# A change to a kernel

A Trainium2 kernel in raw Bass. Each change is traced through the code before it is run; then its result is given, and at the end why.

## The inputs

From the reference program:

~~~python
D_MODEL = 1024
BATCH = 1
SEQ = 256
DEPTH = 1
DEC_BATCH = 8
DEC_SEQ = 1
PAST_LEN = 1024
PAGE_SIZE = 128
CONV_WIDTH = D_MODEL // 4
CONV_K = 3
ATTN_HEAD_DIM = 64
ATTN_HEADS = (D_MODEL - CONV_WIDTH) // ATTN_HEAD_DIM
ATTN_WIDTH = ATTN_HEADS * ATTN_HEAD_DIM
D_MIX = CONV_WIDTH + ATTN_WIDTH
D_IN_PROJ = 3 * CONV_WIDTH + 3 * ATTN_WIDTH
DILATED_PATTERNS = ((128, 1), (512, 4), (2048, 16))
WINDOW_MAX = max(w for w, _ in DILATED_PATTERNS)
ATTN_SCALE = 1.0 / math.sqrt(ATTN_HEAD_DIM)
N_BUCKETS = 32
MAX_DISTANCE = WINDOW_MAX
MEM_TOKENS = 256
MEM_HEADS = 4
MEM_HEAD_DIM = D_MODEL // MEM_HEADS
MEM_WIDTH = MEM_HEADS * MEM_HEAD_DIM
MEM_SCALE = 1.0 / math.sqrt(MEM_HEAD_DIM)
N_EXPERTS = 32
TOP_K = 4
D_FF = D_MODEL
SWIGLU_LIMIT = 7.0
SWIGLU_ALPHA = 1.702
EXPERT_BLOCK = 128
LN_EPS = 1e-5
DEEPNORM_ALPHA = (2 * DEPTH) ** 0.25
DEEPNORM_BETA = (8 * DEPTH) ** -0.25
NEG_INF = -1e30
kernel_name = 'hymba_conv_dilated_attn_moe_decoder_step'
~~~

The reference program's inputs, by name, type and shape:

~~~text
x_prompt: float32 [1, 256, 1024]
x_sample: float32 [8, 1, 1024]
mem_prompt: float32 [1, 256, 1024]
cache_win_k: float32 [1, 8, 1024, 12, 64]
cache_win_v: float32 [1, 8, 1024, 12, 64]
state_conv: float32 [1, 8, 2, 256]
cache_mem_k: float32 [1, 8, 256, 4, 256]
cache_mem_v: float32 [1, 8, 256, 4, 256]
rel_bias_table: float32 [32, 12]
w_in: float32 [1, 1024, 3072]
w_conv: float32 [1, 3, 256]
w_out: float32 [1, 1024, 1024]
ln1_g: float32 [1, 1024]
ln1_b: float32 [1, 1024]
w_mem_q: float32 [1, 1024, 1024]
w_mem_k: float32 [1, 1024, 1024]
w_mem_v: float32 [1, 1024, 1024]
w_mem_o: float32 [1, 1024, 1024]
ln2_g: float32 [1, 1024]
ln2_b: float32 [1, 1024]
w_router: float32 [1, 1024, 32]
b_router: float32 [1, 32]
w_gate_up: float32 [1, 32, 1024, 2048]
b_gate_up: float32 [1, 32, 2048]
w_down: float32 [1, 32, 1024, 1024]
b_down: float32 [1, 32, 1024]
ln3_g: float32 [1, 1024]
ln3_b: float32 [1, 1024]
~~~

## The kernel

This version passes the check below. Parts that the changes do not touch are left out, as marked.

~~~python
import math
from contextlib import ExitStack
import numpy as np
import concourse.bass as bass
from concourse import mybir
F32 = mybir.dt.float32
BF16 = mybir.dt.bfloat16
I32 = mybir.dt.int32
ALU = mybir.AluOpType
ACT = mybir.ActivationFunctionType
AX = mybir.AxisListType
P = 128
D = 1024
DC = D // P
NP_ = 256
NS = 8
T = NP_ + NS
TCH = [(0, P), (P, P), (2 * P, NS)]
CW = 256
H = 12
E = 64
AW = H * E
HP = H // 2
NPROJ = 3 * CW + 3 * AW
MH = 4
MT = 256
NX = 32
TOPK = 4
SLOTS = 64
EPS = 1e-5
ALPHA = 2 ** 0.25
PAST = 1024
PATTERNS = ((128, 1), (512, 4), (2048, 16))
NEG = -1e30
RING = 12
ROWB = (4, 6, 0)
LASTB = (6, 2, 0)
LORDER = (1, 0, 2)
BY_DVE = 5
BY_ACT = (5, 6)
GB0, GC0, HH0, Q0, K0, V0 = 0, 2, 4, 6, 12, 18
def reach(d):
    return sum(1 for w, s in PATTERNS if 0 <= d <= w and d % s == 0)
def bucket(d):
    half = 16
    if d < half:
        return d
    f = np.log(np.float32(d) / np.float32(half)) / np.float32(math.log(2048 / half)) * np.float32(half)
    return min(half + int(f), 31)
def sample_positions():
    pos = [p for p in range(PAST) if reach(PAST - p)]
    return pos
def constants():
# ... lines 54 to 56 left out
    parts["iota"] = np.tile(np.arange(1, SLOTS + 1), (P, 2))
# ... lines 58 to 61 left out
    def column(d):
        c = np.zeros(P)
        c[bucket(max(d, 0))] = 1
        c[32] = math.log(reach(d)) if reach(d) else NEG
        return c
# ... lines 67 to 69 left out
    parts["limit"] = np.tile(np.arange(1, 5) * SLOTS, (P, 1))
# ... lines 71 to 75 left out
CONST, CONST_AT = constants()
NCONST = CONST.shape[1]
def stream():
    s = [("xp", 0), ("mp", 0)] + [("win", i) for i in range(12)]
    for i in range(4):
        s += [("qb", i), ("wk", 2 * i), ("wk", 2 * i + 1), ("wmv", i)]
    s += [("wmk", i) for i in range(4)] + [("wv", b) for b in range(NS)]
    s += [("wout", i) for i in range(4)] + [("wmq", i) for i in range(4)]
    for i in range(4):
        s += [("mqb", i), ("mk", 2 * i), ("mk", 2 * i + 1)]
    s += [("mv", b) for b in range(NS)] + [("wmo", i) for i in range(4)]
    return s
STREAM = stream()
AT = {key: n for n, key in enumerate(STREAM)}
NPRE = len(STREAM)
FILL = {1: 0, 2: 1, 4: 2, 5: 3, 7: 4, 8: 5, 10: 6, 11: 7}
PER_EXPERT = 12
ESLOTS = 16
ROUND = 4 * PER_EXPERT
def decoder_layer(nc, x_prompt, x_sample, mem_prompt, cache_win_k, cache_win_v, state_conv, cache_mem_k,
# ... lines 96 to 99 left out
    with ctx:
        def sem(name):
            return ctx.enter_context(nc.semaphore(name))
        ring = ctx.enter_context(nc.sbuf_tensor("ring", [P, RING, 2048], F32))
        ARENA = 28600
        arena = ctx.enter_context(nc.sbuf_tensor("arena", [P, ARENA], F32))
        nswi = ctx.enter_context(nc.sbuf_tensor("nswi", [1, 4], I32))
        ps = ctx.enter_context(nc.psum_tensor("ps", [P, 8, 512], F32))
        psf = ps[:, :, :].rearrange("p b n -> p (b n)")
        scratch_bias = nc.dram_tensor("scratch_bias", [H, P, 384], F32, kind="Internal").ap()
        scratch_q = nc.dram_tensor("scratch_q", [NS, AW], F32, kind="Internal").ap()
        scratch_mq = nc.dram_tensor("scratch_mq", [NS, D], F32, kind="Internal").ap()
        scratch_self = nc.dram_tensor("scratch_self", [NS, H], F32, kind="Internal").ap()
        top = [0]
        def region(n):
            a = top[0]
            top[0] += n
            assert top[0] <= ARENA, top[0]
            return a
        def view(a, *dims):
            n = int(np.prod(dims))
            v = arena[:, a:a + n]
            if len(dims) == 2:
                return v.rearrange("p (a b) -> p a b", a=dims[0])
            if len(dims) == 3:
                return v.rearrange("p (a b c) -> p a b c", a=dims[0], b=dims[1])
            return v
        a_const = region(NCONST)
        cst = view(a_const, NCONST)
        def con(name):
            a, n = CONST_AT[name]
            return cst[:, a:a + n]
        ident = con("ident")
        a_small = region(700)
        small = view(a_small, 700)
        cut = [0]
        def tiny(n):
            a = cut[0]
            cut[0] += n
            assert cut[0] <= 700
            return small[:, a:a + n]
        a_xT = region(DC * T)
        xT = view(a_xT, DC, T)
        a_xh = region(3 * D)
        xh = view(a_xh, 3, D)
# ... lines 145 to 157 left out
        bias = view(a_bias, H, 256)
# ... lines 159 to 179 left out
        gcol = [tiny(DC) for _ in range(2)]
        bcol = [tiny(DC) for _ in range(2)]
        mx, nm, sm, rs = (tiny(4).rearrange("p (a b) -> p a b", a=2) for _ in range(4))
        ssm = tiny(8)
        stats = tiny(36).rearrange("p (t n) -> p t n", t=3)
        mv = tiny(6).rearrange("p (t n) -> p t n", t=3)
        rstd = tiny(6).rearrange("p (t n) -> p t n", t=3)
        tab = tiny(H)
        tab8 = tiny(NS * H)
        bsm = tiny(2 * H).rearrange("p (c h) -> p c h", c=2)
        brc = tiny(1)
        bself = tiny(1)
        sself = tiny(1)
        dself = tiny(H)
        a_low = a_small + cut[0]
        tiny(P)
        beforeb, onesb = (arena[:, a_low + 64 * i:a_low + 64 * i + 64].bitcast(BF16) for i in range(2))
        m0 = a_proj
        xTe = view(m0, DC, P)
# ... lines 199 to 218 left out
        assert m2 + 804 + T + 2 * D <= a_bias + D
        extra = [view(a, 2048) for a in (a_memT, a_memv, a_lg, a_bias + D)]
        yo = view(a_memT, 3, D)
        landed = [sem(f"landed{s}") for s in range(RING)]
        landed_extra = [sem(f"landed_extra{i}") for i in range(4)]
        s_const = sem("s_const")
        s_par = sem("s_par")
        s_late = sem("s_late")
        s_g3 = sem("s_g3")
        s_stored = sem("s_stored")
        s_yst = sem("s_yst")
        s_kvst = sem("s_kvst")
        s_mst = sem("s_mst")
        s_zero = sem("s_zero")
        s_xT = sem("s_xT")
        s_xT_out = sem("s_xT_out")
# ... lines 235 to 280 left out
        s_ln = sem("s_ln")
        s_var = sem("s_var")
        s_sq = sem("s_sq")
        s_xh = sem("s_xh")
        s_lt = sem("s_lt")
        s_lt_out = sem("s_lt_out")
        s_lt_odd = sem("s_lt_odd")
# ... lines 288 to 296 left out
        dve_own = sem("dve_own")
# ... lines 298 to 321 left out
        def loads(n):
            return {"wk": 3, "wv": 3, "qb": 0, "mqb": 0}.get(STREAM[n][0], 1)
        def landed_at(n):
            return 16 * sum(loads(m) for m in range(n % RING, n + 1, RING))
        LBASE = [16 * sum(loads(m) for m in range(s, NPRE, RING)) for s in range(RING)]
        def arrived(eng, key):
            n = AT[key]
            if key[0] in ("qb", "mqb"):
                if key[0] == "qb":
                    eng.wait_ge(s_spread, 16 * (key[1] + 1))
                else:
                    eng.wait_ge(s_mq[key[1]], 16)
                return
            eng.wait_ge(landed[n % RING], landed_at(n))
        def slot(key):
            return ring[:, AT[key] % RING, :]
        def quarters(key):
            return slot(key).rearrange("p (k n) -> p k n", k=4)
        def halves(key):
            return slot(key).rearrange("p (k n) -> p k n", k=2)
        DENSE = ["win"] * 6 + ["wmv"] * 2 + ["wmk"] * 2 + ["wout"] * 2 + ["wmq"] * 2 + ["wmo"] * 2
        GROUP0 = {w: DENSE.index(w) for w in ("win", "wmv", "wmk", "wout", "wmq", "wmo")}
        TILE0 = {"win": 0, "wmv": 24, "wmk": 28, "wout": 32, "wmq": 40, "wmo": 48}
        def reader_done(eng, n):
# ... lines 346 to 360 left out
            elif what == "mqb":
                if 2 * i < BY_DVE:
                    eng.wait_ge(s_kr2, min(2 * i + 2, BY_DVE))
                if 2 * i + 1 >= BY_DVE:
                    eng.wait_ge(s_kq, NS + 2 * i + 2 - BY_DVE)
            elif what == "mk":
                if i in BY_ACT:
                    eng.wait_ge(s_ka, BY_ACT.index(i) + 1)
                else:
                    eng.wait_ge(s_kr2, min(i, BY_DVE) + 1)
            else:
                eng.wait_ge(s_sav, i // 4 + 1 + (2 if what == "mv" else 0))
        def expert_slot(m):
            m %= ESLOTS
            return extra[m] if m < 4 else ring[:, (NPRE + m - 4) % RING, :]
        def expert_landed(m):
            m %= ESLOTS
            return landed_extra[m] if m < 4 else landed[(NPRE + m - 4) % RING]
        def item_arrived(eng, r, m):
            base = 0 if m % ESLOTS < 4 else LBASE[(NPRE + m % ESLOTS - 4) % RING]
            eng.wait_ge(expert_landed(m), 48 * r + (16 * (m // ESLOTS) + 16 + base))
        gate_rows = w_gate_up[0]
        down_rows = w_down[0]
        pos = sample_positions()
        assert pos == list(range(0, 512, 16)) + list(range(512, 896, 4)) + list(range(896, PAST))
        block = ctx.enter_context(nc.Block())
        @block.sync
        def _(sp):
            sp.dma_start(ring[:, 0, :].rearrange("p (k n) -> p k n", k=2),
                         x_prompt[0].rearrange("(k p) n -> p k n", p=P)).then_inc(landed[0], 16)
            sp.dma_start(cst, const).then_inc(s_const, 16)
            sp.dma_start(xh[0:NS, 2, :], x_sample.rearrange("b s d -> (b s) d")).then_inc(s_const, 16)
            sp.dma_start(tab[0:NX, :], rel_bias_table).then_inc(s_const, 16)
            sp.dma_start(xh[0:2 * NS, 0, 0:CW], state_conv[0].rearrange("b k c -> (b k) c")).then_inc(s_const, 16)
            for n, (what, i) in enumerate(STREAM):
                if n == 0 or what in ("qb", "mqb"):
                    continue
                if n >= RING:
                    reader_done(sp, n - RING)
                done = landed[n % RING]
                two = ring[:, n % RING, :].rearrange("p (k n) -> p k n", k=2)
                if what == "mp":
                    sp.dma_start(two, mem_prompt[0].rearrange("(k p) n -> p k n", p=P)).then_inc(done, 16)
# ... lines 404 to 419 left out
            def item_load(e0, m):
                e, i = e0 + m // PER_EXPERT, m % PER_EXPERT
                dst, done = expert_slot(m), expert_landed(m)
                if i < 8:
                    src = gate_rows[bass.ds(e, 1), i * P:(i + 1) * P, :].rearrange("a p n -> (a p) n")
                    sp.dma_start(dst, src).then_inc(done, 16)
                else:
                    src = down_rows[bass.ds(e, 1), (i - 8) * 2 * P:(i - 7) * 2 * P, :].rearrange(
                        "a (k p) n -> p (a k) n", p=P)
                    sp.dma_start(dst.rearrange("p (k n) -> p k n", k=2), src).then_inc(done, 16)
            def item_read(k0, m):
                k, i = k0 + m // PER_EXPERT, m % PER_EXPERT
                if i < 7:
                    sp.wait_ge(e_wu, 7 * k + (i + 1))
                elif i == 7:
                    sp.wait_ge(e_gu, k + 1)
                elif i < 11:
                    sp.wait_ge(e_du, 3 * k + (i - 7))
                else:
                    sp.wait_ge(e_dn, k + 1)
            def round_loads(e0, before):
                for m in range(ROUND):
                    if m < ESLOTS:
                        item_read(before, m + ROUND - ESLOTS)
                    else:
                        item_read(before + 4, m - ESLOTS)
                    item_load(e0, m)
            sp.wait_ge(s_sc, H + MH)
            item_load(0, 0)
            sp.wait_ge(s_av, H + MH)
            sp.wait_ge(s_mst, 32)
            item_load(0, 1)
# ... lines 452 to 480 left out
            sp.wait_ge(s_mst, 16 * 2)
        @block.gpsimd
        def _(pool):
            nc.gpsimd.memset(tab[NX:NX + 1, :], 1.0).then_inc(s_zero, 1)
            pool.wait_ge(s_zero, 1)
            nc.gpsimd.memset(bgu, 0.0).then_inc(s_zero, 1)
            pool.wait_ge(s_const, 64)
            pool.wait_ge(s_zero, 2)
            nc.gpsimd.tensor_copy(tab8[0:NX + 1, :].rearrange("p (b h) -> p b h", b=NS),
                                  tab[0:NX + 1, :].unsqueeze(1).broadcast_to((NX + 1, NS, H))).then_inc(s_zero, 1)
            pool.dma_start(bgu[0:NX, :], b_gate_up[0]).then_inc(s_par, 16)
            with nc.allow_non_contiguous_dma(reason="columns of small parameters"):
                for k in range(3):
                    pool.dma_start(wc[:, k, :], w_conv[0, k].rearrange("(c p) -> p c", p=P)).then_inc(s_par, 16)
                for g, b, gc, bc in ((ln1_g, ln1_b, gcol[0], bcol[0]), (ln2_g, ln2_b, gcol[1], bcol[1])):
                    pool.dma_start(gc, g[0].rearrange("(c p) -> p c", p=P)).then_inc(s_par, 16)
                    pool.dma_start(bc, b[0].rearrange("(c p) -> p c", p=P)).then_inc(s_par, 16)
# ... lines 498 to 501 left out
            pool.wait_ge(s_bscr, 16)
            pool.dma_start(bias, bass.AP(scratch_bias.tensor, P - 1, [[383, P], [P * 384, H], [1, 256]])).then_inc(
                s_bias, 16)
            def spread(kind, src, width, i, done):
                n = AT[(kind, i)]
                reader_done(pool, n - RING)
                dst = ring[:, n % RING, 0:2 * width].rearrange("p (b n) -> p b n", b=2)
                pool.dma_start(dst, src[2 * i:2 * i + 2].unsqueeze(0).broadcast_to((P, 2, width))).then_inc(
                    done, 16)
            def products(kq, kk, width, b):
                arrived(pool, (kq, b // 2))
                arrived(pool, (kk, b))
                q = slot((kq, b // 2))[:, (b % 2) * width:(b % 2 + 1) * width]
                k = halves((kk, b))[:, :, 0:width]
                nc.gpsimd.tensor_tensor(k, k, q.unsqueeze(1).broadcast_to((P, 2, width)), ALU.mult).then_inc(
                    s_kq, 1)
# ... lines 518 to 562 left out
            pool.wait_ge(s_g3, 32)
            pool.wait_ge(s_xh, 7)
            nc.gpsimd.tensor_tensor(y1, y1, g3[:, 0, :], ALU.mult).then_inc(s_y1, 1)
            pool.wait_ge(s_y1, 1)
            nc.gpsimd.tensor_tensor(y1, y1, g3[:, 1, :], ALU.add).then_inc(s_y1, 1)
        @block.scalar
        def _(act):
            for c in range(DC):
                act.wait_ge(s_xT, c + 1)
                nc.scalar.copy(xT[:, c, :], ps[:, c % 4, 0:T]).then_inc(s_xT_out, 1)
            def dense_out(n, dst, width, scale=1.0):
                act.wait_ge(s_dn, n + 1)
                nc.scalar.activation(dst, ps[:, n % 4, 0:width], ACT.Copy, scale=scale).then_inc(s_dn_out, 1)
            for n in range(24):
                dense_out(n, proj[:, n, :], T, 0.125 if Q0 <= n < K0 else 1.0)
            def expo(h, wide_):
                act.wait_ge(s_nm, h + 1)
                b = h % 2
                parts = ((0, 256), (256, 512)) if wide_ else ((0, 128), (128, 384))
                for c, (a, z) in enumerate(parts):
                    src = ps[:, 4 + b, a:z] if wide_ else lg[:, b, a:z]
                    nc.scalar.activation(lg[:, b, a:z], src, ACT.Exp, bias=nm[:, b, c:c + 1],
                                         accum_out=sm[:, b, c:c + 1]).then_inc(s_ex, 1)
            def pt_out(h, n):
                act.wait_ge(s_pt, h + 1)
                if h >= 2:
                    act.wait_ge(s_av, h - 1)
                nc.scalar.copy(pt[:, h % 2, 0:n], ps[:, 6, 0:n]).then_inc(s_pt_out, 1)
            def av_out(h):
                act.wait_ge(s_av, h + 1)
                r = E * (h % 2)
                nc.scalar.copy(mixT[r:r + E, 2 + h // 2, 0:NP_], ps[r:r + E, 7, 0:NP_]).then_inc(s_av_out, 1)
# ... lines 595 to 608 left out
            def sample_exp(k, n, own_score):
                act.wait_ge(s_snm, k + 1)
                nc.scalar.activation(es[0:n, 0:256], ps[0:n, 4, 0:256], ACT.Exp, bias=ssm[0:n, 2:3],
                                     accum_out=ssm[0:n, 3:4]).then_inc(s_sex, 1)
                if own_score:
                    nc.scalar.activation(es[0:n, 256:257], ssm[0:n, 0:1], ACT.Exp,
                                         bias=ssm[0:n, 2:3]).then_inc(s_sex, 1)
            def sample_av_out(k, width):
                for g in range(2):
                    act.wait_ge(s_sav, 2 * k + g + 1)
                    nc.scalar.copy(avs[:, g, 0:width], psf[:, 2048 + 1024 * g:2048 + 1024 * g + width]).then_inc(
                        s_sav_out, 1)
            def layer_norm(k):
                for t, (_, n) in enumerate(TCH):
                    act.wait_ge(s_var, 3 * k + t + 1)
                    nc.scalar.activation(rstd[0:n, t, 0:1], rstd[0:n, t, 0:1], ACT.Sqrt).then_inc(s_sq, 1)
                    act.wait_ge(s_mr, 3 * k + t + 1)
                    nc.scalar.activation(xh[0:n, t, :], psf[0:n, 512 * ROWB[t]:512 * ROWB[t] + D], ACT.Identity,
                                         bias=mv[0:n, t, 1:2], scale=rstd[0:n, t, 1:2]).then_inc(s_xh, 1)
                for c in range(0, DC, 2):
                    act.wait_ge(s_lt, DC * k + c + 1)
                    nc.scalar.activation(xT[:, c, :], ps[:, c % 4, 0:T], ACT.Identity, bias=bcol[k][:, c:c + 1],
                                         scale=gcol[k][:, c:c + 1]).then_inc(s_lt_out, 1)
            def last_layer_norm():
                for i, t in enumerate(LORDER):
                    n = TCH[t][1]
                    act.wait_ge(s_var, 6 + i + 1)
                    nc.scalar.activation(rstd[0:n, t, 0:1], rstd[0:n, t, 0:1], ACT.Sqrt).then_inc(s_sq, 1)
                    if i == 0:
                        act.wait_ge(s_mr, 6 + 1)
                        nc.scalar.activation(yo[0:n, t, :], psf[0:n, 512 * LASTB[t]:512 * LASTB[t] + D],
                                             ACT.Identity, bias=mv[0:n, t, 1:2], scale=rstd[0:n, t, 1:2]).then_inc(
                                                 s_xh, 1)
            def key_sum(b):
                act.wait_ge(s_kq, NS + b - BY_DVE + 1)
                for c in range(2):
                    for h in range(MH):
                        v = halves(("mk", b))[:, c, MT * h:MT * h + MT]
                        to = (c * NS + b) * MH + h
                        ins = nc.scalar.activation(v, v, ACT.Copy, accum_out=ssc[:, to:to + 1])
                ins.then_inc(s_ka, 1)
            sample_exp(0, NS * H, True)
            sample_av_out(0, AW)
            act.wait_ge(s_par, 16 * 9)
            act.wait_ge(s_mst, 32)
            layer_norm(0)
            for n in range(40, 48):
                dense_out(n, mqT[:, n - 40, :], T, 1.0 / 16)
            for h in range(H, H + MH + 2):
                if h < H + MH:
                    expo(h, True)
                if H + 1 <= h <= H + MH:
                    pt_out(h - 1, 512)
                if h >= H + 2:
                    act.wait_ge(s_av, h - 1)
                    j = h - 2 - H
                    nc.scalar.copy(mixT[:, 2 * j:2 * j + 2, 0:NP_],
                                   ps[:, 7, :].rearrange("p (c n) -> p c n", c=2)).then_inc(s_av_out, 1)
                if h == H + MH:
                    key_sum(BY_ACT[0])
            key_sum(BY_ACT[1])
            sample_exp(1, NS * MH, False)
            sample_av_out(1, D)
            layer_norm(1)
            for t, (_, n) in enumerate(TCH):
                act.wait_ge(s_x2, t + 1)
                b = (4, 6, 2)[t]
                nc.scalar.copy(xh[0:n, t, :], psf[0:n, 512 * b:512 * b + D]).then_inc(s_x2_out, 1)
            act.wait_ge(s_rt_out, 3)
            nc.scalar.activation(rex, rex, ACT.Exp).then_inc(s_gex, 1)
# ... lines 679 to 699 left out
            with act.Fori(0, pairs_but_one) as it:
                pair(it)
            pair(pairs_but_one, last=True)
            last_layer_norm()
        @block.vector
        def _(dve):
            own = [0]
            def link(ins):
                own[0] += 1
                ins.then_inc(dve_own, 1)
                dve.wait_ge(dve_own, own[0])
            dve.wait_ge(s_const, 64)
            for c in range(DC):
                dve.wait_ge(s_mT, c + 1)
                nc.vector.tensor_copy(memT[:, c, :], ps[:, 4 + c % 4, 0:MT]).then_inc(s_mT_out, 1)
            nc.vector.tensor_copy(beforeb, con("before")).then_inc(s_low, 1)
            nc.vector.tensor_copy(onesb, con("ones")).then_inc(s_low, 1)
            dve.wait_ge(s_bt, 1)
            nc.vector.tensor_copy(lg[0:H, 0, 0:384], ps[0:H, 4, 0:384]).then_inc(s_bt_out, 1)
# ... lines 719 to 739 left out
            def rows_out(k, dst, n, width):
                b = (4, 4, 6, 4, 6, 4, 6)[k] if k < 7 else 4
                dve.wait_ge(s_nat, k + 1)
                nc.vector.tensor_copy(dst, psf[0:n, 512 * b:512 * b + width]).then_inc(s_nat_out, 1)
# ... lines 744 to 756 left out
            def head_max(h):
# ... lines 758 to 767 left out
                dve.wait_ge(dve_own, own[0])
                nc.vector.tensor_scalar(nm[:, b, :], mx[:, b, :], -1.0, None, ALU.mult).then_inc(s_nm, 1)
            def head_norm(h, parts):
                b = h % 2
                dve.wait_ge(s_ex, 2 * h + 2)
                link(nc.vector.reciprocal(rs[:, b, :], sm[:, b, :]))
                for c, (a, z) in enumerate(parts):
                    ins = nc.vector.tensor_scalar(lg[:, b, a:z], lg[:, b, a:z], rs[:, b, c:c + 1], None, ALU.mult)
                    ins.then_inc(s_pn, 1)
            def key_sums(kk, width, heads, b, n_products, done):
                dve.wait_ge(s_kq, n_products)
                n = width // heads
                src = halves((kk, b))[:, :, 0:width].rearrange("p c (h e) -> p c h e", e=n)
                dst = ssc[:, 0:2 * NS * heads].rearrange("p (c b h) -> p c b h", c=2, b=NS)[:, :, b, :]
                nc.vector.tensor_reduce(dst, src, AX.X, ALU.add).then_inc(done, 1)
            def key_scores(b):
                arrived(dve, ("mqb", b // 2))
                arrived(dve, ("mk", b))
                for c in range(2):
                    for h in range(MH):
                        k = halves(("mk", b))[:, c, MT * h:MT * h + MT]
                        q = slot(("mqb", b // 2))[:, (b % 2) * D + MT * h:(b % 2) * D + MT * h + MT]
                        to = (c * NS + b) * MH + h
                        ins = nc.vector.tensor_tensor_reduce(k, k, q, 1.0, 0.0, ALU.mult, ALU.add,
                                                             ssc[:, to:to + 1])
                ins.then_inc(s_kr2, 1)
# ... lines 794 to 803 left out
            def sample_softmax(k, heads):
# ... lines 805 to 810 left out
                if k == 0:
                    link(nc.vector.tensor_copy(ssm[0:n, 0:1], sself[0:n, :]))
                    link(nc.vector.tensor_tensor(ssm[0:n, 1:2], ssm[0:n, 1:2], ssm[0:n, 0:1], ALU.max))
                nc.vector.tensor_scalar(ssm[0:n, 2:3], ssm[0:n, 1:2], -1.0, None, ALU.mult).then_inc(s_snm, 1)
                dve.wait_ge(s_sex, 2 if k == 0 else 3)
                if k == 0:
                    link(nc.vector.tensor_tensor(ssm[0:n, 3:4], ssm[0:n, 3:4], es[0:n, 256:257], ALU.add))
                link(nc.vector.reciprocal(ssm[0:n, 4:5], ssm[0:n, 3:4]))
                w = 257 if k == 0 else 256
                nc.vector.tensor_scalar(es[0:n, 0:w], es[0:n, 0:w], ssm[0:n, 4:5], None, ALU.mult).then_inc(s_spn, 1)
                link(nc.vector.memset(pts, 0.0))
                if k == 0:
# ... lines 823 to 843 left out
            def residual(n0):
                for n in range(n0, n0 + DC):
                    dve.wait_ge(s_dn, n + 1)
                    x = xT[:, n - n0, :]
                    nc.vector.scalar_tensor_tensor(x, x, ALPHA, ps[:, n % 4, 0:T], ALU.mult, ALU.add).then_inc(
                        s_dn_out, 1)
            def stats_of(k, i, t, bank):
                n = TCH[t][1]
                dve.wait_ge(s_ln, 3 * k + i + 1)
                for j in range(2):
                    own[0] += 1
                    nc.vector.bn_stats(stats[0:n, t, 6 * j:6 * j + 6], ps[0:n, bank + j, :]).then_inc(dve_own, 1)
                dve.wait_ge(dve_own, own[0])
                link(nc.vector.bn_aggr(mv[0:n, t, :], stats[0:n, t, :]))
                nc.vector.tensor_scalar(rstd[0:n, t, 0:1], mv[0:n, t, 1:2], EPS, None, ALU.add).then_inc(s_var, 1)
            def scale_of(k, i, t, shift):
                n = TCH[t][1]
                dve.wait_ge(s_sq, 3 * k + i + 1)
                link(nc.vector.reciprocal(rstd[0:n, t, 1:2], rstd[0:n, t, 0:1]))
                if shift:
                    nc.vector.scalar_tensor_tensor(mv[0:n, t, 1:2], mv[0:n, t, 0:1], -1.0, rstd[0:n, t, 1:2],
                                                   ALU.mult, ALU.mult).then_inc(s_mr, 1)
            def layer_norm(k):
                stats_of(k, 0, 0, ROWB[0])
                stats_of(k, 1, 1, ROWB[1])
                scale_of(k, 0, 0, True)
                stats_of(k, 2, 2, ROWB[2])
                scale_of(k, 1, 1, True)
                scale_of(k, 2, 2, True)
                for c in range(1, DC, 2):
                    dve.wait_ge(s_lt, DC * k + c + 1)
                    nc.vector.tensor_scalar(xT[:, c, :], ps[:, c % 4, 0:T], gcol[k][:, c:c + 1],
                                            bcol[k][:, c:c + 1], ALU.mult, ALU.add).then_inc(s_lt_odd, 1)
            def last_layer_norm():
                dve.wait_ge(s_g3, 32)
                for i, t in enumerate(LORDER):
                    n = TCH[t][1]
                    stats_of(2, i, t, LASTB[t])
                    if i:
                        nc.vector.scalar_tensor_tensor(
                            yo[0:n, t, :], psf[0:n, 512 * LASTB[t]:512 * LASTB[t] + D], mv[0:n, t, 0:1],
                            g3[0:n, 0, :], ALU.subtract, ALU.mult).then_inc(s_g3d, 1)
                    scale_of(2, i, t, i == 0)
                    if i:
                        dve.wait_ge(s_g3d, i)
                        nc.vector.scalar_tensor_tensor(yo[0:n, t, :], yo[0:n, t, :], rstd[0:n, t, 1:2],
                                                       g3[0:n, 1, :], ALU.mult, ALU.add).then_inc(s_yo, 1)
# ... lines 891 to 900 left out
            def mem_head_max(h):
                b = h % 2
                dve.wait_ge(s_sc, h + 1)
                link(nc.vector.tensor_reduce(mx[:, b, :], ps[:, 4 + b, :].rearrange("p (c m) -> p c m", c=2), AX.X,
                                             ALU.max))
                dve.wait_ge(s_pt, h - 1)
                nc.vector.tensor_scalar(nm[:, b, :], mx[:, b, :], -1.0, None, ALU.mult).then_inc(s_nm, 1)
            mem_parts = ((0, 256), (256, 512))
            mem_head_max(H)
            for h in range(H, H + MH):
                if h > H:
                    key_scores(h - 1 - H)
                head_norm(h, mem_parts)
                if h + 1 < H + MH:
                    mem_head_max(h + 1)
            for b in range(MH - 1, BY_DVE):
                key_scores(b)
            for b in range(BY_DVE, NS):
                if b not in BY_ACT:
                    key_sums("mk", D, MH, b, NS + b - BY_DVE + 1, s_kr2)
            sample_softmax(1, MH)
            sample_pick(1)
            residual(48)
# ... lines 924 to 932 left out
            dve.wait_ge(s_rt, 1)
            nc.vector.tensor_scalar(lgTs[0:NX, :], ps[0:NX, 0, 0:T], brc[0:NX, :], None, ALU.add).then_inc(
                s_rt_out, 1)
            dve.wait_ge(s_rt, 2)
# ... lines 937 to 953 left out
                nc.vector.tensor_tensor_scan(cum[:, t, :], con("ones")[:, 0:NX], eqm[:, t, :], left[:, t:t + 1],
                                             ALU.mult, ALU.add).then_inc(dve_own, 1)
# ... lines 956 to 969 left out
            def select(q):
                nc.vector.tensor_tensor(Sel, iota4, posm[:, :, bass.ds(q, 2)].unsqueeze(3).broadcast_to(four),
                                        ALU.is_equal).then_inc(e_sel, 1)
            def pick_biases(q):
                nc.vector.tensor_copy(selE, ident[:, bass.ds(q, 2)].unsqueeze(2).broadcast_to((P, 2, SLOTS))
                                      ).then_inc(e_sb, 1)
            def advance(q, n):
                dve.wait_ge(e_sel, n)
                nc.vector.tensor_tensor(SelG, Sel, gat[:, :, bass.ds(q, 2)].unsqueeze(3).broadcast_to(four),
                                        ALU.mult).then_inc(e_selg, 1)
                nc.vector.tensor_scalar(posm[:, :, bass.ds(q, 2)], posm[:, :, bass.ds(q, 2)], -float(SLOTS), None,
                                        ALU.add).then_inc(e_pos, 1)
# ... lines 982 to 996 left out
            dve.wait_ge(s_x2, 3)
            nc.vector.tensor_scalar(xT, xT, ALPHA, None, ALU.mult).then_inc(s_alpha, 1)
            dve.wait_ge(s_rt, 4)
            for half in range(2):
                nc.vector.tensor_copy(SelT[0:NX, half, :], ps[0:NX, 3, 0:T]).then_inc(s_rt_out, 1)
            def clamp(k):
                dve.wait_ge(e_gu, k + 1)
                nc.vector.tensor_scalar(g2, ps[:, 0, :], 7.0, None, ALU.min).then_inc(e_g2, 1)
                dve.wait_ge(e_act, k + 1)
                nc.vector.tensor_scalar(u2, ps[:, 1, :], 7.0, -7.0, ALU.min, ALU.max).then_inc(e_u2, 1)
            def swiglu(k):
                dve.wait_ge(e_u2, k + 2)
                nc.vector.scalar_tensor_tensor(u2, u2, 1.0, g2, ALU.add, ALU.mult).then_inc(e_mul, 1)
                dve.wait_ge(e_mul, k + 1)
                dve.wait_ge(e_sig, k + 1)
                dve.wait_ge(e_at, k + 1)
                nc.vector.tensor_tensor(act_, u2, sg_, ALU.mult).then_inc(e_act, 1)
            def add_scattered(n):
                dve.wait_ge(e_y_out, DC * n + 1)
                for c in range(DC):
                    dve.wait_ge(e_y, DC * n + (c + 1))
                    nc.vector.tensor_tensor(xT[:, c, :], xT[:, c, :], ps[:, 2 + c % 2, 0:T], ALU.add).then_inc(
                        e_y_out, 1)
            dve.wait_ge(s_alpha, 1)
# ... lines 1021 to 1040 left out
            nc.vector.tensor_copy(yb[:, 1, :], ps[:, 5, :]).then_inc(s_yb_last, 1)
            last_layer_norm()
        @block.tensor
        def _(pe):
            mm = nc.tensor.matmul
            tp = nc.tensor.transpose
            pe.wait_ge(s_const, 64)
            pe.wait_ge(s_zero, 3)
            arrived(pe, ("xp", 0))
            x2 = halves(("xp", 0))
            for c in range(DC):
                if c >= 4:
                    pe.wait_ge(s_xT_out, c - 3)
                cols = slice(P * c, P * c + P)
                tp(ps[:, c % 4, 0:P], x2[:, 0, cols], ident)
                tp(ps[:, c % 4, P:2 * P], x2[:, 1, cols], ident)
                tp(ps[:, c % 4, NP_:T], xh[0:NS, 2, cols], ident[0:NS, 0:NS]).then_inc(s_xT, 1)
            arrived(pe, ("mp", 0))
            m2_ = halves(("mp", 0))
            for c in range(DC):
                if c >= 4:
                    pe.wait_ge(s_mT_out, c - 3)
                tp(ps[:, 4 + c % 4, 0:P], m2_[:, 0, P * c:P * c + P], ident)
                tp(ps[:, 4 + c % 4, P:2 * P], m2_[:, 1, P * c:P * c + P], ident).then_inc(s_mT, 1)
            pe.wait_ge(s_mT_out, DC)
            oh = con("oh")[0:NX + 1, :]
            tb = tab[0:NX + 1, :]
            mm(ps[0:H, 4, 0:384], tb, oh[:, 0:384], start=True, stop=True)
            for c in range(2):
                mm(ps[:, 5, c * H:(c + 1) * H], oh[:, 384 + c * P:384 + (c + 1) * P], tb, start=True, stop=True)
            mm(ps[0:NS * H, 5, 32:33], tab8[0:NX + 1, :], oh[:, 640:641], start=True, stop=True)
            for c in range(2):
                ins = tp(ps[:, 6, 16 * c:16 * c + 16], xh[0:2 * NS, 0, P * c:P * c + P], ident[0:2 * NS, 0:2 * NS])
            ins.then_inc(s_bt, 1)
            def dense_half(what, i, tiles):
                arrived(pe, (what, i))
                w = quarters((what, i))
                count = len(tiles)
# ... lines 1079 to 1091 left out
            def columns(x):
                return [(lambda n: ps[:, n % 4, 0:T],
                         lambda w, k, kk, j=j: w[:, k, P * j:P * j + P],
                         lambda w, k, kk: x[:, kk, :]) for j in range(4)]
            def token_rows(x):
                return [(lambda n: ps[:, n % 4, :],
                         lambda w, k, kk, m=m: x[:, kk, P * m:P * m + P],
                         lambda w, k, kk: w[:, k, :]) for m in range(2)]
# ... lines 1100 to 1102 left out
            def turn(k, src, col, n, chunks):
                b = (4, 4, 6, 4, 6, 4, 6)[k] if k < 7 else 4
                if k in (3, 4, 5, 6):
                    pe.wait_ge(s_nat_out, k - 1)
                for c in range(chunks):
                    ins = tp(psf[0:n, 512 * b + P * c:512 * b + P * c + P], src[:, c, col:col + n], ident)
                ins.then_inc(s_nat, 1)
# ... lines 1110 to 1118 left out
            def scores(h):
                r, c, b = E * (h % 2), h // 2, 4 + h % 2
                if h >= 2:
                    pe.wait_ge(s_nm, h - 1)
                q = proj[r:r + E, Q0 + c, :]
                k = proj[r:r + E, K0 + c, :]
                mm(ps[:, b, 0:P], q[:, 0:P], k[:, 0:P], start=True, stop=True)
                mm(ps[:, b, P:3 * P], q[:, P:2 * P], k[:, 0:2 * P], start=True, stop=True).then_inc(s_sc, 1)
            def probs_turned(h):
                pe.wait_ge(s_pn, 2 * h + 2)
                if h >= 1:
                    pe.wait_ge(s_pt_out, h)
                for j in range(3):
                    ins = tp(ps[:, 6, P * j:P * j + P], lg[:, h % 2, P * j:P * j + P], ident)
                ins.then_inc(s_pt, 1)
            def values(h):
                pe.wait_ge(s_pt_out, h + 1)
                if h >= 1:
                    pe.wait_ge(s_av_out, h)
                r = E * (h % 2)
                v = vnat[:, :, E * h:E * h + E]
                mm(ps[r:r + E, 7, 0:P], v[:, 0, :], pt[:, h % 2, 0:P], start=True, stop=True)
                mm(ps[r:r + E, 7, P:NP_], v[:, 0, :], pt[:, h % 2, P:NP_], start=True, stop=False)
                mm(ps[r:r + E, 7, P:NP_], v[:, 1, :], pt[:, h % 2, NP_:NP_ + P], start=False,
                   stop=True).then_inc(s_av, 1)
            pe.wait_ge(s_nat_out, 7)
            for step in range(H + 2):
# ... lines 1146 to 1163 left out
            def sample_attention(k, heads, vv, width):
# ... lines 1165 to 1168 left out
                else:
                    pe.wait_ge(s_av_out, H + MH)
                    pe.wait_ge(s_kr2, NS - len(BY_ACT))
                    pe.wait_ge(s_ka, len(BY_ACT))
                for c in range(2):
                    ins = tp(ps[0:n, 4, P * c:P * c + P], ssc[:, n * c:n * c + n], ident)
# ... lines 1175 to 1211 left out
            def layer_norm(k):
                if k < 2:
                    pe.wait_ge(s_dn_out, 40 if k == 0 else 56)
                for t, (t0, n) in enumerate(TCH):
                    b = ROWB[t]
                    for c in range(DC):
                        ins = tp(psf[0:n, 512 * b + P * c:512 * b + P * c + P], xT[:, c, t0:t0 + n], ident)
                    ins.then_inc(s_ln, 1)
                if k == 2:
                    return
                pe.wait_ge(s_xh, 3 * k + 3)
                for c in range(DC):
                    if c >= 4:
                        pe.wait_ge(s_lt_odd if c % 2 else s_lt_out, 4 * k + (c - 4) // 2 + 1)
                    for t, (t0, n) in enumerate(TCH):
                        ins = tp(ps[:, c % 4, t0:t0 + n], xh[0:n, t, P * c:P * c + P], ident[0:n, 0:n])
                    ins.then_inc(s_lt, 1)
                pe.wait_ge(s_lt_out, 4 * k + 4)
                pe.wait_ge(s_lt_odd, 4 * k + 4)
            layer_norm(0)
            for i in range(4):
                dense_half("wmq", i, columns(xT))
            pe.wait_ge(s_dn_out, 48)
            turn(7, mqT, NP_, NS, DC)
            for h in range(H, H + MH + 2):
                j = h - H
                if j < MH:
# ... lines 1239 to 1273 left out
            def x2_rows(t):
                (t0, n), b = TCH[t], (4, 6, 2)[t]
                for c in range(DC):
                    ins = tp(psf[0:n, 512 * b + P * c:512 * b + P * c + P], xT[:, c, t0:t0 + n], ident)
                ins.then_inc(s_x2, 1)
# ... lines 1279 to 1296 left out
            def gather():
                for c in range(DC):
                    for t, (_, n) in enumerate(TCH):
                        ins = mm(ps[:, 6 + c // 4, P * (c % 4):P * (c % 4) + P], xh[0:n, t, P * c:P * c + P],
                                 Sel[0:n, t].rearrange("p a s -> p (a s)"), start=(t == 0), stop=(t == 2))
                ins.then_inc(e_gx, 1)
# ... lines 1303 to 1326 left out
            def turn_act():
                for q in range(4):
                    ins = tp(ps[:, 2, P * q:P * q + P], act_[:, P * q:P * q + P], ident)
                ins.then_inc(e_at, 1)
            def down(r, k):
                for i in range(4):
                    item_arrived(pe, r, PER_EXPERT * k + 8 + i)
                    w = expert_slot(PER_EXPERT * k + 8 + i).rearrange("p (k n) -> p k n", k=2)
                    for kk in range(2):
                        m = 2 * i + kk
                        x = actT[:, m % 4, 64 * (m // 4):64 * (m // 4) + 64]
                        for j in range(2):
                            half = j if k % 2 == 0 else 1 - j
                            ins = mm(ps[64 * j:64 * j + 64, 4 + half, :], x, w[:, kk, 512 * half:512 * half + 512],
                                     start=(m == 0), stop=(m == 7), skip_group_check=True)
                    ins.then_inc(e_du if i < 3 else e_dn, 1)
            def scatter():
                for c in range(DC):
                    half = c // 4
                    if c >= 2:
                        pe.wait_ge(e_y_out, scattered[0] + c)
                    mm(ps[:, 2 + c % 2, 0:T], yb[:, half, P * (c % 4):P * (c % 4) + P], SelT[:, half, :],
                       start=True, stop=True).then_inc(e_y, 1)
            scattered = [0]
            pe.sem_inc(e_at, 1)
# ... lines 1352 to 1354 left out
            def sum_turned(t, half):
                t0, n = TCH[t]
                for c in range(4 * half, 4 * half + 4):
                    a = 512 * LASTB[t] + P * c
                    mm(psf[0:n, a:a + P], xT[:, c, t0:t0 + n], ident, start=(c % 4 == 0), stop=False,
                       skip_group_check=True)
# ... lines 1361 to 1416 left out
_INS = ["x_prompt", "x_sample", "mem_prompt", "cache_win_k", "cache_win_v", "state_conv", "cache_mem_k",
# ... lines 1418 to 1420 left out
_OUTS = [(1, NP_, D), (NS, 1, D), (1, 1, NP_, H, E), (1, 1, NP_, H, E), (1, 1, 2, CW), (1, 1, MT, MH, D // MH),
         (1, 1, MT, MH, D // MH), (1, NS, 1, H, E), (1, NS, 1, H, E), (1, NS, 2, CW)]
def kernel(**inputs):
# ... lines 1424 to 1429 left out
    for name in _INS:
        a = _np.ascontiguousarray(inputs[name])
        arrays[f"in_{name}_dram"] = a
        args.append(nc.dram_tensor(f"in_{name}_dram", a.shape, _mybir.dt.from_np(a.dtype), kind="ExternalInput").ap())
    arrays["shape_constants"] = CONST
    args.append(nc.dram_tensor("shape_constants", CONST.shape, _mybir.dt.float32, kind="ExternalInput").ap())
    for i, shape in enumerate(_OUTS):
        args.append(nc.dram_tensor(f"out_{i}_dram", shape, _mybir.dt.float32, kind="ExternalOutput").ap())
# ... lines 1438 to 1441 left out
~~~

## The check

Each version is built for the chip and then run in the instruction-level simulator with its race detector on. The run must end, and the outputs must be finite and agree with the reference within bounds. A version can fail by a data race, a semaphore race, a deadlock, NaN or inf, wrong values, a read of memory that it has not written, or a refusal by the build. The simulator fills memory that was never written with NaN and refuses most reads of bytes that still belong to an earlier tile.

## Change 1, to the kernel above

~~~diff
--- before.py
+++ after.py
@@ -189,6 +189,7 @@
         bsm = tiny(2 * H).rearrange("p (c h) -> p c h", c=2)
         brc = tiny(1)
         bself = tiny(1)
+        warm = tiny(2)
         sself = tiny(1)
         dself = tiny(H)
         a_low = a_small + cut[0]
@@ -222,6 +223,8 @@
         landed = [sem(f"landed{s}") for s in range(RING)]
         landed_extra = [sem(f"landed_extra{i}") for i in range(4)]
         s_const = sem("s_const")
+        s_ident = sem("s_ident")
+        s_x0 = sem("s_x0")
         s_par = sem("s_par")
         s_late = sem("s_late")
         s_g3 = sem("s_g3")
@@ -386,10 +389,14 @@
         block = ctx.enter_context(nc.Block())
         @block.sync
         def _(sp):
-            sp.dma_start(ring[:, 0, :].rearrange("p (k n) -> p k n", k=2),
-                         x_prompt[0].rearrange("(k p) n -> p k n", p=P)).then_inc(landed[0], 16)
-            sp.dma_start(cst, const).then_inc(s_const, 16)
-            sp.dma_start(xh[0:NS, 2, :], x_sample.rearrange("b s d -> (b s) d")).then_inc(s_const, 16)
+            sp.dma_start(ident, const[:, 0:P]).then_inc(s_ident, 16)
+            for j in range(2):
+                sp.dma_start(halves(("xp", 0))[:, :, 512 * j:512 * j + 512],
+                             x_prompt[0].rearrange("(k p) n -> p k n", p=P)[:, :, 512 * j:512 * j + 512]).then_inc(
+                                 s_x0 if j == 0 else landed[0], 16)
+                if j == 0:
+                    sp.dma_start(xh[0:NS, 2, :], x_sample.rearrange("b s d -> (b s) d")).then_inc(s_ident, 16)
+            sp.dma_start(cst[:, P:NCONST], const[:, P:NCONST]).then_inc(s_const, 16)
             sp.dma_start(tab[0:NX, :], rel_bias_table).then_inc(s_const, 16)
             sp.dma_start(xh[0:2 * NS, 0, 0:CW], state_conv[0].rearrange("b k c -> (b k) c")).then_inc(s_const, 16)
             for n, (what, i) in enumerate(STREAM):
@@ -484,7 +491,7 @@
             nc.gpsimd.memset(tab[NX:NX + 1, :], 1.0).then_inc(s_zero, 1)
             pool.wait_ge(s_zero, 1)
             nc.gpsimd.memset(bgu, 0.0).then_inc(s_zero, 1)
-            pool.wait_ge(s_const, 64)
+            pool.wait_ge(s_const, 48)
             pool.wait_ge(s_zero, 2)
             nc.gpsimd.tensor_copy(tab8[0:NX + 1, :].rearrange("p (b h) -> p b h", b=NS),
                                   tab[0:NX + 1, :].unsqueeze(1).broadcast_to((NX + 1, NS, H))).then_inc(s_zero, 1)
@@ -627,7 +634,7 @@
                                          bias=mv[0:n, t, 1:2], scale=rstd[0:n, t, 1:2]).then_inc(s_xh, 1)
                 for c in range(0, DC, 2):
                     act.wait_ge(s_lt, DC * k + c + 1)
-                    nc.scalar.activation(xT[:, c, :], ps[:, c % 4, 0:T], ACT.Identity, bias=bcol[k][:, c:c + 1],
+                    nc.scalar.activation(xT[:, c, :], ps[:, 2 + c % 4, 0:T], ACT.Identity, bias=bcol[k][:, c:c + 1],
                                          scale=gcol[k][:, c:c + 1]).then_inc(s_lt_out, 1)
             def last_layer_norm():
                 for i, t in enumerate(LORDER):
@@ -649,6 +656,7 @@
                 ins.then_inc(s_ka, 1)
             sample_exp(0, NS * H, True)
             sample_av_out(0, AW)
+            nc.scalar.activation(warm[:, 0:1], con("ones")[:, 0:1], ACT.Sqrt)
             act.wait_ge(s_par, 16 * 9)
             act.wait_ge(s_mst, 32)
             layer_norm(0)
@@ -664,11 +672,11 @@
                     j = h - 2 - H
                     nc.scalar.copy(mixT[:, 2 * j:2 * j + 2, 0:NP_],
                                    ps[:, 7, :].rearrange("p (c n) -> p c n", c=2)).then_inc(s_av_out, 1)
-                if h == H + MH:
-                    key_sum(BY_ACT[0])
-            key_sum(BY_ACT[1])
+                if h >= H + MH - 1 and h < H + MH - 1 + len(BY_ACT):
+                    key_sum(BY_ACT[h - (H + MH - 1)])
             sample_exp(1, NS * MH, False)
             sample_av_out(1, D)
+            nc.scalar.activation(warm[:, 1:2], con("ones")[:, 0:1], ACT.Sqrt)
             layer_norm(1)
             for t, (_, n) in enumerate(TCH):
                 act.wait_ge(s_x2, t + 1)
@@ -708,7 +716,7 @@
                 own[0] += 1
                 ins.then_inc(dve_own, 1)
                 dve.wait_ge(dve_own, own[0])
-            dve.wait_ge(s_const, 64)
+            dve.wait_ge(s_const, 48)
             for c in range(DC):
                 dve.wait_ge(s_mT, c + 1)
                 nc.vector.tensor_copy(memT[:, c, :], ps[:, 4 + c % 4, 0:MT]).then_inc(s_mT_out, 1)
@@ -847,12 +855,14 @@
                     x = xT[:, n - n0, :]
                     nc.vector.scalar_tensor_tensor(x, x, ALPHA, ps[:, n % 4, 0:T], ALU.mult, ALU.add).then_inc(
                         s_dn_out, 1)
-            def stats_of(k, i, t, bank):
+            def stats_of(k, i, t, bank, between=lambda: None):
                 n = TCH[t][1]
                 dve.wait_ge(s_ln, 3 * k + i + 1)
                 for j in range(2):
                     own[0] += 1
                     nc.vector.bn_stats(stats[0:n, t, 6 * j:6 * j + 6], ps[0:n, bank + j, :]).then_inc(dve_own, 1)
+                    if j == 0:
+                        between()
                 dve.wait_ge(dve_own, own[0])
                 link(nc.vector.bn_aggr(mv[0:n, t, :], stats[0:n, t, :]))
                 nc.vector.tensor_scalar(rstd[0:n, t, 0:1], mv[0:n, t, 1:2], EPS, None, ALU.add).then_inc(s_var, 1)
@@ -865,14 +875,12 @@
                                                    ALU.mult, ALU.mult).then_inc(s_mr, 1)
             def layer_norm(k):
                 stats_of(k, 0, 0, ROWB[0])
-                stats_of(k, 1, 1, ROWB[1])
-                scale_of(k, 0, 0, True)
-                stats_of(k, 2, 2, ROWB[2])
-                scale_of(k, 1, 1, True)
+                stats_of(k, 1, 1, ROWB[1], lambda: scale_of(k, 0, 0, True))
+                stats_of(k, 2, 2, ROWB[2], lambda: scale_of(k, 1, 1, True))
                 scale_of(k, 2, 2, True)
                 for c in range(1, DC, 2):
                     dve.wait_ge(s_lt, DC * k + c + 1)
-                    nc.vector.tensor_scalar(xT[:, c, :], ps[:, c % 4, 0:T], gcol[k][:, c:c + 1],
+                    nc.vector.tensor_scalar(xT[:, c, :], ps[:, 2 + c % 4, 0:T], gcol[k][:, c:c + 1],
                                             bcol[k][:, c:c + 1], ALU.mult, ALU.add).then_inc(s_lt_odd, 1)
             def last_layer_norm():
                 dve.wait_ge(s_g3, 32)
@@ -908,12 +916,11 @@
             mem_parts = ((0, 256), (256, 512))
             mem_head_max(H)
             for h in range(H, H + MH):
-                if h > H:
-                    key_scores(h - 1 - H)
                 head_norm(h, mem_parts)
                 if h + 1 < H + MH:
                     mem_head_max(h + 1)
-            for b in range(MH - 1, BY_DVE):
+                key_scores(h - H)
+            for b in range(MH, BY_DVE):
                 key_scores(b)
             for b in range(BY_DVE, NS):
                 if b not in BY_ACT:
@@ -1044,11 +1051,11 @@
         def _(pe):
             mm = nc.tensor.matmul
             tp = nc.tensor.transpose
-            pe.wait_ge(s_const, 64)
-            pe.wait_ge(s_zero, 3)
-            arrived(pe, ("xp", 0))
+            pe.wait_ge(s_ident, 32)
             x2 = halves(("xp", 0))
             for c in range(DC):
+                if c % 4 == 0:
+                    pe.wait_ge(landed[0] if c else s_x0, 16)
                 if c >= 4:
                     pe.wait_ge(s_xT_out, c - 3)
                 cols = slice(P * c, P * c + P)
@@ -1063,6 +1070,8 @@
                 tp(ps[:, 4 + c % 4, 0:P], m2_[:, 0, P * c:P * c + P], ident)
                 tp(ps[:, 4 + c % 4, P:2 * P], m2_[:, 1, P * c:P * c + P], ident).then_inc(s_mT, 1)
             pe.wait_ge(s_mT_out, DC)
+            pe.wait_ge(s_const, 48)
+            pe.wait_ge(s_zero, 3)
             oh = con("oh")[0:NX + 1, :]
             tb = tab[0:NX + 1, :]
             mm(ps[0:H, 4, 0:384], tb, oh[:, 0:384], start=True, stop=True)
@@ -1219,12 +1228,16 @@
                     ins.then_inc(s_ln, 1)
                 if k == 2:
                     return
-                pe.wait_ge(s_xh, 3 * k + 3)
-                for c in range(DC):
-                    if c >= 4:
-                        pe.wait_ge(s_lt_odd if c % 2 else s_lt_out, 4 * k + (c - 4) // 2 + 1)
+                for t, (t0, n) in enumerate(TCH):
+                    pe.wait_ge(s_xh, 3 * k + t + 1)
+                    for c in range(4):
+                        ins = tp(ps[:, 2 + c, t0:t0 + n], xh[0:n, t, P * c:P * c + P], ident[0:n, 0:n])
+                        if t == 2:
+                            ins.then_inc(s_lt, 1)
+                for c in range(4, DC):
+                    pe.wait_ge(s_lt_odd if c % 2 else s_lt_out, 4 * k + (c - 4) // 2 + 1)
                     for t, (t0, n) in enumerate(TCH):
-                        ins = tp(ps[:, c % 4, t0:t0 + n], xh[0:n, t, P * c:P * c + P], ident[0:n, 0:n])
+                        ins = tp(ps[:, 2 + c % 4, t0:t0 + n], xh[0:n, t, P * c:P * c + P], ident[0:n, 0:n])
                     ins.then_inc(s_lt, 1)
                 pe.wait_ge(s_lt_out, 4 * k + 4)
                 pe.wait_ge(s_lt_odd, 4 * k + 4)
~~~

### Trace

1. Diff, in order.
 - `warm = tiny(2)`: two fp32 columns in `small`, before `sself`, `dself` and `a_low`.
 - New semaphores `s_ident`, `s_x0`.
 - SP: `ident` gets its own DMA (`s_ident`). `x_prompt` is split into two column halves (`s_x0`, `landed[0]`). `x_sample` moves to `s_ident`. The rest of `cst` stays on `s_const`.
 - Pool and DVE: `s_const` 64 becomes 48.
 - ACT and DVE `layer_norm`: banks `c % 4` become `2 + c % 4`.
 - ACT: two warming `Sqrt` activations, and `key_sum` moves into the head loop.
 - DVE: `stats_of` takes a `between` callback. `key_scores` is moved.
 - PE: start waits are split, and the transposes back in `layer_norm` are reordered by token tile.

2. `tiny(2)`. The printed cuts are 16+16+16+8+36+6+6+12+96+24+1+1+1+12 = 251, plus 2 and the 128 at `a_low`: 381 of 700. Lines 145 to 179 may cut more, so the total cannot be formed; the growth is 8 bytes. `a_low` moves by two fp32 words, so the BF16 bitcasts stay element-aligned. `beforeb` and `onesb` use 64 words each, exactly the `tiny(P)`.

3. Constants. `ident` is filled from `const[:, 0:P]`, the rest from `const[:, P:NCONST]`. Is `ident` at column 0? The deciding lines of `constants` are left out (54 to 56). They stand before `iota`, the place of a first part; nothing printed contradicts offset 0. Given that, every column of `cst` is written exactly once.

4. Counts. `s_const` now gets the `cst` rest, `tab` and `state_conv`: 3 × 16 = 48, the full total, so a wait for 48 means all three have landed. `s_ident` gets `ident` and `x_sample`: 32, and PE waits for 32. The Trainium skill's DMA page warns that only a full count on a semaphore shared by DMAs in flight proves landing; both waits ask for the full count.

5. Who uses `ident` or `x_sample` without waiting on `s_ident`? DVE reads `ident` in `pick_biases`, but DVE has waited on `s_mT`, which PE increments after `pe.wait_ge(s_ident, 32)`. PE reads `xh[0:NS, 2, cols]` after the same wait. `state_conv` in `xh[0:2 * NS, 0, ...]`, `oh`, `tab` and `tab8` are read by PE only after the moved `pe.wait_ge(s_const, 48)` and `pe.wait_ge(s_zero, 3)`. Before those, the PE touches only `x2`, `m2_`, the sample rows and `ident`.

6. The `x_prompt` halves. Half 0 fills columns 0 to 511 of both row blocks, half 1 columns 512 to 1023. At c=0 PE waits for `s_x0` 16; c=3 reads columns 384 to 511, still in half 0. At c=4 it waits for `landed[0]` 16; c=7 ends at 1023. `landed_at(0)` is 16, unchanged, so later counts on slot 0 hold. Slot 0 is refilled by n=12 after `reader_done(0)`, whose branch is left out; the last `s_xT` increment follows both PE waits, so a wait for the reader of all eight columns covers both writes.

7. `stats_of` with `between`. For t=1: wait `s_ln` 3k+2, first `bn_stats`, then `scale_of(k,0,0)`, second `bn_stats`, then `dve.wait_ge(dve_own, own[0])`. `own[0]` is read at that moment, after the `link` in `scale_of` has added one, so the wait covers both statistics. Does the callback block? It wants `s_sq` 3k+1, which ACT gives after `s_var` 3k+1 from `stats_of(k,0,0)`, already issued. For t=2 it wants `s_sq` 3k+2; ACT must first finish the tile 0 normalise, which needs `s_mr` 3k+1 from the previous callback. No cycle. `scale_of` overwrites `mv[..., 1:2]` after the `EPS` addition read it, since `s_sq` follows `s_var`.

8. New banks. Rows of tiles 0, 1, 2 sit in banks 4–5, 6–7, 0–1. The transposes back take banks 2, 3, 4, 5, so c=2 and c=3 write over tile 0's rows. Can PE get there while they are read? PE waits for `s_xh` 3k+1. That is ACT's completed read of banks 4–5, and ACT waited for `s_mr`, behind DVE's statistics of them. While tile 0 is transposed, DVE and ACT read banks 6–7 and 0–1 only: different banks, which the Trainium skill's PSUM page says run clean together. Banks 2–3 last held dense outputs; `s_dn_out` 40 or 56 covers their reads.

9. `s_lt` counts: at t=2, c=0..3 add one each, then c=4..7 one each; 8 per k, matching `DC * k + c + 1`. The consumer of c=0 starts only after tile 2's transpose, the last write into its bank. c=4 writes bank 2 after `s_lt_out` 4k+1; c=5 writes bank 3 after `s_lt_odd` 4k+1; c=7 writes bank 5 after `s_lt_odd` 4k+2. Each is the evacuation of c−4. The tile spans 0–127, 128–255 and 256–263 do not overlap in a bank, and nothing accumulates across them. The closing waits 4k+4 stand before the next users (`wmq` in banks 0–3, `x2_rows` from bank 4).

10. Warm activations. Input `con("ones")[:, 0:1]` is covered by DVE's `s_const` wait, reached through `s_snm` in `sample_exp`. Output columns 0 and 1 differ and nobody reads them. Both operands are SBUF fp32, the function is already used here.

11. `key_scores`. Old order: norm 12, max 13, scores 0, norm 13, max 14, scores 1, norm 14, max 15, scores 2, norm 15, scores 3, 4. New: after each norm and max, scores `h - H`, then `range(4, 5)`. The sequence is identical.

12. `key_sum` on ACT: b=5 at h=15, b=6 at h=16, the latter before the last copy at h=17. Could ACT stall for ever on `s_kq` 9 while PE wants `pt_out(15)`? Product 5 needs `mqb` 2 (n=56) and `mk` 5 (n=58), which reuse the slots of n=44 and n=46, `wout` and `wmq`, finished before the memory heads; n=59 and n=60 reuse 47 and 48. SP first meets a memory-phase reader at n=62 (`mqb` 0), after these loads. Pool's own lines 518 to 562 are left out, so its queue order is not fully seen; the printed needs of `products` do not depend on head 15. `ssc` columns differ per b, and `s_ka` still counts 1 for b=5 and 2 for b=6, as `reader_done` asks.

13. Weighing. Counts, banks and order all close. The riskiest new access is the transpose into banks 4–5 while the other tiles are still being normalised; `pe.wait_ge(s_xh, 3 * k + t + 1)` closes it. Residual doubt lies in the offset of `ident`, Pool's hidden order and any hidden `s_const` wait. The forecast is a pass.

Verdict before the run: it passes the check (chance of passing: 88 in 100).

### Result

The version passed the check.

## Why change 1 passed

A near version failed with a data race:

~~~text
PsumBankConflict: PSUM bank conflict (core 0): PE WRITE(ps) and the earlier DVE READ(ps) both use PSUM bank 0, partitions 0-31, and nothing orders them: the earlier instruction is DVE instruction #206 and engine PE is only synchronized with DVE instructions through #202.
Prior Instruction I-1969 : DVE BNStats wait:S[s_ln]>=3 out=[dt.float32@arena_set+1391:[[28600, 8], [1, 6]]] in=[dt.float32@ps_set:[[4096, 8], [1, 512]]]  update:S[dve_own]++1
[cut]
~~~

From that version to this one:

~~~diff
--- before.py
+++ after.py
@@ -635,5 +635,5 @@
                 for c in range(0, DC, 2):
                     act.wait_ge(s_lt, DC * k + c + 1)
-                    nc.scalar.activation(xT[:, c, :], ps[:, c % 4, 0:T], ACT.Identity, bias=bcol[k][:, c:c + 1],
+                    nc.scalar.activation(xT[:, c, :], ps[:, 2 + c % 4, 0:T], ACT.Identity, bias=bcol[k][:, c:c + 1],
                                          scale=gcol[k][:, c:c + 1]).then_inc(s_lt_out, 1)
             def last_layer_norm():
@@ -881,5 +881,5 @@
                 for c in range(1, DC, 2):
                     dve.wait_ge(s_lt, DC * k + c + 1)
-                    nc.vector.tensor_scalar(xT[:, c, :], ps[:, c % 4, 0:T], gcol[k][:, c:c + 1],
+                    nc.vector.tensor_scalar(xT[:, c, :], ps[:, 2 + c % 4, 0:T], gcol[k][:, c:c + 1],
                                             bcol[k][:, c:c + 1], ALU.mult, ALU.add).then_inc(s_lt_odd, 1)
             def last_layer_norm():
@@ -1232,5 +1232,5 @@
                     pe.wait_ge(s_xh, 3 * k + t + 1)
                     for c in range(4):
-                        ins = tp(ps[:, c, t0:t0 + n], xh[0:n, t, P * c:P * c + P], ident[0:n, 0:n])
+                        ins = tp(ps[:, 2 + c, t0:t0 + n], xh[0:n, t, P * c:P * c + P], ident[0:n, 0:n])
                         if t == 2:
                             ins.then_inc(s_lt, 1)
@@ -1238,5 +1238,5 @@
                     pe.wait_ge(s_lt_odd if c % 2 else s_lt_out, 4 * k + (c - 4) // 2 + 1)
                     for t, (t0, n) in enumerate(TCH):
-                        ins = tp(ps[:, c % 4, t0:t0 + n], xh[0:n, t, P * c:P * c + P], ident[0:n, 0:n])
+                        ins = tp(ps[:, 2 + c % 4, t0:t0 + n], xh[0:n, t, P * c:P * c + P], ident[0:n, 0:n])
                     ins.then_inc(s_lt, 1)
                 pe.wait_ge(s_lt_out, 4 * k + 4)
~~~

The change lets PE turn tile 0 back before tiles 1 and 2 are finished: `pe.wait_ge(s_xh, 3 * k + t + 1)` replaces one wait for `3 * k + 3`. At t=0 that wait covers ACT's normalise of banks 4 and 5 and, through `s_mr`, DVE's statistics of them, but no read of tile 2's rows. Tile 2's rows still stand in banks 0 and 1, since `ROWB = (4, 6, 0)`.

The line that keeps this right is `ps[:, 2 + c, t0:t0 + n]`: c = 0..3 land in banks 2 to 5. Banks 2 and 3 were released by the `s_dn_out` wait, and banks 4 and 5 by the `s_xh` wait. Banks 6, 7, 0 and 1 stay untouched.

The near version wrote `ps[:, c, t0:t0 + n]`, banks 0 to 3. Its message names DVE's `BNStats` with `S[s_ln]>=3`, eight partitions: the first statistics of tile 2 at k=0, reading bank 0. PE was synchronised only through DVE #202, and the read is #206. The named PE write is likely tile 0's c=0 transpose. The deciding rule is in the message, two engines in one bank and partitions 0-31 with nothing ordering them, and the Trainium skill's PSUM page states it too. In the original kernel the wait for `3 * k + 3` protected banks 0 and 1, and the `s_dn_out` wait released banks 2 and 3.

On a chip. No chip run of this version is shown, and a pass in the simulator leaves that open.

The trace in hindsight. The forecast was right. Step 8 decided it: it asked whether PE can reach the new banks while rows are still being read, and found that DVE and ACT then read only banks 6, 7, 0 and 1. The near run confirms that nothing orders PE behind the reads of bank 0 at that point. Recounted: 381 of 700 columns from the printed cuts, 48 and 32 as full counts, `s_kq` 9 for b=5, stream places 56 and 58 reusing 44 and 46, and the unchanged `key_scores` order. Step 3 rested on the unprinted offset of `ident`, step 6 on part of `reader_done`, step 12 on Pool's left-out lines; the pass settles these doubts for this check.

To carry over. When a wait for all tiles is split into one wait per tile, list the PSUM banks still read for the later tiles, and check that the earlier tile's new writes share no bank and quadrant with readers that neither the shorter wait nor an earlier wait or barrier covers.
